# A change to a kernel

A Trainium2 kernel in Tile. Each change is traced through the code before it is run; then its result is given, and at the end why.

## The inputs

From the reference program:

~~~python
D_MODEL = 1024
BATCH = 1
SEQ = 256
DEPTH = 1
GLA_HEADS = 4
GLA_DK = 64
GLA_DV = 128
GLA_LOWRANK = 16
GLA_TAU = 16.0
GLA_CHUNK = 64
MOBA_HEADS = 8
MOBA_DH = 64
MOBA_BLOCK = 256
MOBA_TOPK = 3
MOBA_QCHUNK = 128
REL_BUCKETS = 32
REL_MAX_DIST = 128
MEM_LEN = 256
MEM_HEADS = 4
MEM_DH = 128
N_GROUPS = 4
EXPERTS_PER_GROUP = 8
N_EXPERTS = N_GROUPS * EXPERTS_PER_GROUP
TOPK_IN_GROUP = 2
D_EXPERT = 512
MOE_BLOCK = 128
EPS = 1e-6
GLA_QK = GLA_HEADS * GLA_DK
GLA_V = GLA_HEADS * GLA_DV
MOBA_W = MOBA_HEADS * MOBA_DH
MEM_W = MEM_HEADS * MEM_DH
IN_SPLITS = (GLA_QK, GLA_QK, GLA_V, GLA_V, GLA_LOWRANK, MOBA_W, MOBA_W, MOBA_W, D_MODEL, D_MODEL)
D_IN = sum(IN_SPLITS)
SPLIT_POINTS = tuple(sum(IN_SPLITS[:i + 1]) for i in range(len(IN_SPLITS) - 1))
DEPTH_2 = 2
DIFF_HEADS = 4
DIFF_HEAD_DIM = 64
DIFF_WIDTH = DIFF_HEADS * 2 * DIFF_HEAD_DIM
SB_HEADS = 8
SB_HEAD_DIM = 64
SB_WIDTH = SB_HEADS * SB_HEAD_DIM
IN_COLS = 3 * DIFF_WIDTH + 3 * SB_WIDTH + 2 * D_MODEL
def setup_inputs(seed=0):
    out = dict(first_inputs(seed))
    for name, value in second_inputs(seed + 1).items():
        if name != "x":
            out[name + "_2"] = value
    return out
def setup_inputs(seed=0):
    import zlib
    import numpy as np
    out = dict(_drawn_inputs(seed))
    spreads = {}
    factors = {'g_mem': 4.167,
     'g_cross': 3.888,
     'b_gate_2': 8.0,
     'diff_subln_2': 4.814,
     'norm_ffn_2': 3.074,
     'norm_final_2': 8.043,
     'g_moe': 3.242,
     'b_router_group': 8.0,
     'b_router_expert': 3.523}
    for name, (base, spread) in spreads.items():
        noise = np.random.default_rng([zlib.crc32(name.encode()), seed]).standard_normal(out[name].shape)
        drawn = base * np.exp(spread * noise) if base else spread * noise
        out[name] = __import__('jax').numpy.asarray(drawn.astype(out[name].dtype))
    for name, factor in factors.items():
        out[name] = (out[name] * factor).astype(out[name].dtype)
    return out
~~~

## The kernel

This version passes the check below. Parts that the changes do not touch are left out, as marked.

~~~python
import collections
import itertools
import math
from contextlib import ExitStack
import numpy as np
import concourse.bass as bass
import concourse.tile as tile
from concourse import mybir
from concourse._compat import with_exitstack
F32 = mybir.dt.float32
F32R = mybir.dt.float32r
I32 = mybir.dt.int32
AF = mybir.ActivationFunctionType
ALU = mybir.AluOpType
AX = mybir.AxisListType
P = 128
T = 256
NT = T // P
D = 1024
KD = D // P
KC = 2
RAW = 4
MOE_RAW = 9
LAG = 3
EPS = 1e-6
NEG = -1e30
BUCKET_FROM = [16, 19, 21, 24, 27, 31, 35, 40, 46, 52, 59, 67, 77, 87, 99, 113]
def _bucket(d):
    return d if d < 16 else 16 + sum(d >= b for b in BUCKET_FROM) - 1
def make_consts():
    i = np.arange(P)
    s, c = i[:, None], i[None, :]
    f = np.float32
    cols = {}
# ... lines 35 to 38 left out
    cols["ones"] = np.ones((P, P), f)
    cols["before"] = (s < c).astype(f)
    cols["kltq"] = (s < c).astype(f)
    cneg = np.where(c <= s, 0.0, NEG).astype(f)
# ... lines 43 to 47 left out
    cols["down_from"] = np.broadcast_to(64 - np.arange(32, dtype=f), (P, 32))
    cols["order"] = np.broadcast_to(np.arange(32, dtype=f), (P, 32))
    oh = np.zeros((P, 384), f)
    for j in range(384):
        if j <= 255:
            oh[_bucket(255 - j), j] = 1.0
        else:
            oh[32, j] = NEG
    cols["bucket"] = oh
# ... lines 57 to 63 left out
    where, at = {}, 0
# ... lines 65 to 69 left out
CONSTS, WHERE = make_consts()
@with_exitstack
def forward(ctx: ExitStack, tc: tile.TileContext, a: dict, out: bass.AP, dbg=None, upto=99):
    nc = tc.nc
    mm = nc.tensor.matmul
    const = ctx.enter_context(tc.tile_pool(name="const", bufs=1))
    big = ctx.enter_context(tc.tile_pool(name="big", bufs=1))
    wraw = ctx.enter_context(tc.tile_pool(name="wraw", bufs=RAW))
    whi = ctx.enter_context(tc.tile_pool(name="whi", bufs=4))
    wlo = ctx.enter_context(tc.tile_pool(name="wlo", bufs=4))
    tmp = ctx.enter_context(tc.tile_pool(name="tmp", bufs=2))
    gbp = ctx.enter_context(tc.tile_pool(name="gbp", bufs=1))
    sml = ctx.enter_context(tc.tile_pool(name="sml", bufs=3))
    psm = ctx.enter_context(tc.tile_pool(name="psm", bufs=4, space=bass.MemoryType.PSUM))
    pst = ctx.enter_context(tc.tile_pool(name="pst", bufs=2, space=bass.MemoryType.PSUM))
    psa = ctx.enter_context(tc.tile_pool(name="psa", bufs=2, space=bass.MemoryType.PSUM))
    dram = ctx.enter_context(tc.tile_pool(name="dram", bufs=1, space=bass.MemoryType.DRAM))
    def new(pool, shape, dt=F32, name="t", **kw):
        return pool.tile(shape, dt, name=name, tag=name, **kw)
    def bcast_rows(ap, n=P):
        return bass.AP(tensor=ap.tensor, offset=ap.offset, ap=[[0, n]] + [list(x) for x in ap.ap])
    x = new(big, [P, NT, D], name="x")
    ctab = new(const, [P, CONSTS.shape[1]], name="ctab")
    first = WHERE["tri16"][0] + P
    nc.scalar.dma_start(out=ctab[:, 0:first], in_=a["consts"][:, 0:first])
    for t in range(NT):
        nc.sync.dma_start(out=x[:, t], in_=a["x"][0, t * P:(t + 1) * P, :])
    def cst(name):
        at, n = WHERE[name]
        return ctab[:, at:at + n]
# ... lines 100 to 102 left out
    def rstd_of(ss, n, dim, name):
        v = new(sml, [P, 8], name="v_" + name)
        nc.vector.tensor_scalar(v[:, :n], ss, 1.0 / dim, EPS, op0=ALU.mult, op1=ALU.add)
        r = new(sml, [P, 8], name="r_" + name)
        nc.gpsimd.tensor_tensor(r[:, :n], v[:, :n], mhalf[:, :n], op=ALU.pow)
        return r
    def gain(ap, pool=gbp, eng=nc.sync):
        g = new(pool, [P, D], name="gain")
        eng.dma_start(out=g, in_=bcast_rows(ap))
        return g
    def split(pool, shape, name):
        return new(pool, shape, F32R, name=name + "h"), new(pool, shape, F32R, name=name + "l")
    def transpose_split(src, hi, lo, t, nk, scale=None):
        ps = new(pst, [P, 4, P], name="tp")
        for k in range(nk):
            nc.tensor.transpose(ps[:, k, :], src[:, k * P:(k + 1) * P], ident)
        h, l = hi[:, :, t * P:(t + 1) * P], lo[:, :, t * P:(t + 1) * P]
        if scale is None:
            nc.scalar.activation(h, ps[:, :nk], AF.Copy)
            nc.vector.tensor_sub(l, ps[:, :nk], h.bitcast(F32))
        else:
            nc.scalar.activation(h, ps[:, :nk], AF.Copy, scale=scale)
            nc.vector.scalar_tensor_tensor(l, ps[:, :nk], scale, h.bitcast(F32), op0=ALU.mult, op1=ALU.subtract)
    def new_h(pool=big, pre="h"):
        return [split(pool, [P, 4, T], pre + n) for n in "AB"]
    def slices(*halves):
        return [(h[0][:, k], h[1][:, k]) for h in halves for k in range(h[0].shape[1])]
    class Norm:
        def __init__(self, g, pool=big, pre="h"):
            self.g, self.h = g, new_h(pool, pre)
            self.ss = new(sml, [P, 2, NT], name="ss" + pre)
        def feed(self, src, t, half):
            hs = slice(half * 512, half * 512 + 512)
            xg = new(tmp, [P, 512], name="xg")
            nc.vector.tensor_mul(xg, src, self.g[:, hs])
            transpose_split(xg, *self.h[half], t, 4)
            sq = new(tmp, [P, 512], name="sq", bufs=1)
            nc.scalar.activation(sq, src, AF.Square, accum_out=self.ss[:, half, t:t + 1])
        def done(self):
            s2 = new(sml, [P, NT], name="s2")
            nc.vector.tensor_add(s2, self.ss[:, 0], self.ss[:, 1])
            self.r = rstd_of(s2, NT, D, "n")
            self.xs = slices(*self.h)
            return self
        def scale(self, t):
            return self.r[:, t:t + 1]
    def norm_rows(src, g, out):
        ss = new(sml, [P, 1], name="ss")
        nc.scalar.activation(out, src, AF.Square, accum_out=ss)
        r = rstd_of(ss, 1, D, "n")
        nc.vector.scalar_tensor_tensor(out, src, r[:, 0:1], g, op0=ALU.mult, op1=ALU.mult)
    def scaled(dst, src, r, eng):
        if eng == "s":
            nc.scalar.activation(dst, src, AF.Copy, scale=r)
        else:
            nc.vector.tensor_scalar(dst, src, r, None, op0=ALU.mult)
    PIN = "avp"
    def keep(ins, on=True):
        if on:
            tc.keep_in_program_order(ins)
        return ins
    def wload(parts, kc, n, raws=None):
        pool, tag = next(raws) if raws else (wraw, "raw")
        def view(v):
            return v if n == 512 else v.rearrange("p k n -> p (k n)")[:, 0:kc * n].rearrange("p (k n) -> p k n", n=n)
        raw = view(new(pool, [P, KC, 512], name=tag))
        at = 0
        for src in parts:
            w = src.shape[1]
            nc.sync.dma_start(out=raw[:, :kc, at:at + w], in_=src.rearrange("(k p) n -> p k n", p=P))
            at += w
        h = view(new(whi, [P, KC, 512], F32R, name="wh"))
        l = view(new(wlo, [P, KC, 512], F32R, name="wl"))
        keep(nc.scalar.activation(h[:, :kc], raw[:, :kc], AF.Copy), raws)
        keep(nc.vector.tensor_sub(l[:, :kc], raw[:, :kc], h[:, :kc].bitcast(F32)), raws and "v" in PIN)
        return h, l
    def dense(xs, parts, n, evac, tail=1):
        nk = len(xs)
        ps = [new(psm, [P, 512], name="mm") for _ in range(NT)]
        step = KC if n == 512 else nk
        chunks = [(k0, min(step, nk - k0)) for k0 in range(0, nk, step)]
        def go(t, k0, kc, wh, wl):
            for i, (part, ww) in enumerate(((0, wh), (1, wh), (0, wl))):
                for k in range(kc):
                    mm(ps[t][:, :n], xs[k0 + k][part][:, t * P:(t + 1) * P], ww[:, k, :n],
                       start=(k0 == 0 and i == 0 and k == 0), stop=(k0 + kc == nk and i == 2 and k == kc - 1))
        held = []
        for c, (k0, kc) in enumerate(chunks):
            ww = wload([p[k0 * P:(k0 + kc) * P, :] for p in parts], kc, n)
            if c < len(chunks) - tail:
                for t in range(NT):
                    go(t, k0, kc, *ww)
            else:
                held.append((k0, kc, *ww))
        for t in range(NT):
            for c in held:
                go(t, *c)
            evac(t, ps[t])
    def add_to_x(xs, W, then=None):
        for half in range(2):
            hs = slice(half * 512, (half + 1) * 512)
            def evac(t, ps):
                nc.vector.tensor_add(x[:, t, hs], x[:, t, hs], ps)
                if then:
                    then(x[:, t, hs], t, half)
            dense(xs, [W[:, hs]], 512, evac, tail=3 if half else 1)
    def dump(name, ap):
        if dbg is not None and name in dbg:
            nc.sync.dma_start(out=dbg[name], in_=ap)
    gmix = gain(a["g_mix"][0], eng=nc.gpsimd)
    nc.scalar.preload_act_table_set("natural_log_exp_and_others")
    n1 = Norm(gmix)
    for t in range(NT):
        for half in range(2):
# ... lines 217 to 224 left out
    mp = mix.enter_context(tc.tile_pool(name="mixp", bufs=1))
    wah, wa_l = wload([w_in[:, 1536:1536 + P]], KD, P)
    pt = new(psa, [P, 512], name="at")
    for i, (part, ww) in enumerate(((0, wah), (1, wah), (0, wa_l))):
        for k in range(KD):
            mm(pt[:, 0:T], ww[:, k], n1.xs[k][part], start=(i == 0 and k == 0), stop=(i == 2 and k == KD - 1))
    alT = new(mp, [16, T], name="alT")
    nc.vector.tensor_copy(alT, pt[0:16, 0:T])
    pl = new(psa, [P, NT, 256], name="at")
    la = new(mp, [P, NT, 256], name="la")
    for t in range(NT):
        mm(pl[:, t], alT[:, t * P:(t + 1) * P], wal, start=True, stop=True)
        nc.vector.scalar_tensor_tensor(la[:, t], pl[:, t], n1.scale(t), bal, op0=ALU.mult, op1=ALU.add)
    az = new(tmp, [P, 512], name="th").rearrange("p (t n) -> p t n", t=NT)
    nc.scalar.activation(az, la, AF.Abs)
    nc.scalar.activation(az, az, AF.Exp, scale=-1.0)
    nc.scalar.activation(az, az, AF.Ln, bias=1.0)
    nc.vector.scalar_tensor_tensor(la, la, 0.0, az, op0=ALU.min, op1=ALU.subtract)
    pbt = new(psa, [P, 2, T], name="at")
    for j in range(2):
        for t in range(NT):
# ... lines 246 to 254 left out
    nc.scalar.activation(d1, d1, AF.Exp, scale=-1.0)
    nc.scalar.activation(d2, d2, AF.Exp, scale=-1.0)
# ... lines 257 to 260 left out
    def evac(t, pp):
        qk = new(tmp, [P, 512], name="rows")
        scaled(qk, pp, n1.scale(t), "s")
        ps = new(pst, [P, 4, P], name="tp")
        for k in range(4):
            nc.tensor.transpose(ps[:, k, :], qk[:, k * P:(k + 1) * P], ident)
        ts = slice(t * P, (t + 1) * P)
        nc.vector.scalar_tensor_tensor(qe[:, :, ts], ps[:, 0:2], 0.125, qe[:, :, ts], op0=ALU.mult, op1=ALU.mult)
        nc.vector.tensor_mul(ke[:, :, ts], ke[:, :, ts], ps[:, 2:4])
        nc.vector.scalar_tensor_tensor(qi[:, :, ts], ps[:, 0:2], 0.125, qi[:, :, ts], op0=ALU.mult, op1=ALU.mult)
        nc.vector.tensor_mul(kd[:, :, ts], kd[:, :, ts], ps[:, 2:4])
# ... lines 272 to 280 left out
    bdram = dram.tile([8, 384], F32, name="bdram")
    nc.gpsimd.dma_start(out=bdram, in_=brow)
    rdram = dram.tile([P, 8 * 384], F32, name="rdram")
# ... lines 284 to 309 left out
    def rows_into(dst, nrm):
        return lambda t, ps: scaled(dst[:, t], ps, nrm.scale(t), "sv"[t])
# ... lines 312 to 316 left out
        rows = slice(c2 * 64, (c2 + 1) * 64)
# ... lines 318 to 332 left out
    def rows_T(dst, nrm, scale=1.0):
        def evac(t, pp):
            qm = new(tmp, [P, 512], name="rows")
            scaled(qm, pp, nrm.scale(t), "vs"[t])
            ps = new(pst, [P, 4, P], name="tp")
            for k in range(4):
                nc.tensor.transpose(ps[:, k, :], qm[:, k * P:(k + 1) * P], ident)
            nc.scalar.activation(dst[:, :, t * P:(t + 1) * P], ps, AF.Copy, scale=scale)
        return evac
# ... lines 342 to 367 left out
    for half in range(2):
        for t in range(NT):
            nmem.feed(mem[:, t, half * 512:half * 512 + 512], t, half)
    nmem.done()
    def softmax_scores(h, ps, qT, kT, rows, j):
        mm(ps[:, 0:256], qT[rows, j, P:2 * P], kT[rows, j, 0:256], start=True, stop=True)
        mm(ps[:, 256:384], qT[rows, j, 0:P], kT[rows, j, 0:P], start=True, stop=True)
# ... lines 375 to 377 left out
        rows = slice((h % 2) * 64, (h % 2) * 64 + 64)
# ... lines 379 to 385 left out
    def transpose_probs(p, name):
        ps = new(pst, [P, 512], name="tp")
        for b in range(3):
            nc.tensor.transpose(ps[:, b * P:(b + 1) * P], p[:, b * P:(b + 1) * P], ident)
        pT = new(tmp, [P, 3, P], name=name)
        nc.any.tensor_copy(pT, ps[:, 0:384].rearrange("p (b q) -> p b q", b=3))
        return pT
# ... lines 393 to 407 left out
    kTc = new(big, [P, 4, T], name="kTc")
    vc = new(big, [P, NT, 512], name="vc")
# ... lines 410 to 415 left out
    def gates(nrm, zg, W, base, bias=None):
        for i in range(4):
            def evac(t, ps):
                dst = zg[:, i // 2, t, (i % 2) * 512:(i % 2) * 512 + 512]
                if bias is None:
                    scaled(dst, ps, nrm.scale(t), "s")
                else:
                    nc.vector.scalar_tensor_tensor(dst, ps, nrm.scale(t), bias[:, i * 512:(i + 1) * 512], op0=ALU.mult, op1=ALU.add)
            dense(nrm.xs, [W[:, base + 512 * i:base + 512 * (i + 1)]], 512, evac)
    def gate_tanh(zg):
        for i in range(2):
            nc.scalar.activation(zg[:, i], zg[:, i], AF.Tanh, scale=0.5)
    def merge(pool, zg, o1, o2, names, W1, W2, Wout, then):
        for half in range(2):
            hs = slice(half * 512, (half + 1) * 512)
            def evac(t, ps):
                nc.vector.scalar_tensor_tensor(zg[:, 0, t, hs], zg[:, 0, t, hs], 1.0, ps, op0=ALU.add, op1=ALU.mult)
            dense(slices(o1), [W1[:, hs]], 512, evac)
        halves = []
        for half in range(2):
# ... lines 436 to 438 left out
            def evac(t, ps):
                nc.vector.scalar_tensor_tensor(zg[:, 1, t, hs], zg[:, 1, t, hs], 1.0, ps, op0=ALU.add, op1=ALU.mult)
                nc.vector.tensor_add(zg[:, 0, t, hs], zg[:, 0, t, hs], zg[:, 1, t, hs])
                transpose_split(zg[:, 0, t, hs], *m, t, 4, scale=0.5)
# ... lines 443 to 459 left out
    rowp = rawstack.enter_context(tc.tile_pool(name="rowp", bufs=1, reuse_waits="tile"))
    moeraw = rawstack.enter_context(tc.tile_pool(name="moeraw", bufs=MOE_RAW, reuse_waits="tile"))
    def finish():
        for t in range(NT):
            nc.sync.dma_start(out=out[0, t * P:(t + 1) * P, :], in_=x[:, t])
    if upto <= 1:
        return finish()
    with tc.tile_pool(name="crossp", bufs=1, reuse_waits="tile") as cp:
# ... lines 468 to 502 left out
        hTf = [new(big, [P, 4, T], F32R, name=n).bitcast(F32) for n in ("hAh", "hBh")]
        def feed_moe(src, t, half):
            hs = slice(half * 512, half * 512 + 512)
            nc.vector.tensor_mul(xgm[:, t, hs], src, gmoe[:, hs])
            ps = new(pst, [P, 4, P], name="tp")
            for k in range(4):
                nc.tensor.transpose(ps[:, k, :], xgm[:, t, half * 512 + k * P:half * 512 + (k + 1) * P], ident)
            nc.scalar.copy(hTf[half][:, :, t * P:(t + 1) * P], ps)
            sq = new(tmp, [P, 512], name="sq", bufs=1)
            nc.scalar.activation(sq, src, AF.Square, accum_out=ssm[:, half, t:t + 1])
# ... lines 513 to 522 left out
        rm = rstd_of(ss, NT, D, "m")
# ... lines 524 to 537 left out
    mp = moe.enter_context(tc.tile_pool(name="moep", bufs=1, reuse_waits="tile"))
    mp2 = moe.enter_context(tc.tile_pool(name="moep2", bufs=1, reuse_waits="tile"))
    raws = itertools.cycle([(wraw, "raw")] * RAW + [(moeraw, "raw")] * MOE_RAW
                           + [(big, n) for n in ("kTc", "vc", "hBl", "hAl")] + [(gbp, "gain")]
                           + [(big, n) for n in ("hAh", "hBh")])
    def s3(name, n):
        return new(mp, [P, NT, n], name=name)
    def b3(v, n):
        return v.to_broadcast([P, NT, n])
    counting = new(rowp, [P, 2, P], F32R, name="counting")
    before, ones = counting[:, 0], counting[:, 1]
    nc.gpsimd.tensor_copy(before, cst("before"))
    nc.gpsimd.tensor_copy(ones, cst("ones"))
    def each(v):
        return v.rearrange("p t (g o) -> p t g o", o=1).to_broadcast([P, NT, 4, 8])
    def by_group(v):
        return v.rearrange("p t (g e) -> p t g e", g=4)
    tt, stt = nc.vector.tensor_tensor, nc.vector.scalar_tensor_tensor
    order, down_from = cst("order"), cst("down_from")
    def first_max(v, n, name, op=ALU.is_equal):
        m, at, mi, oh = s3("m" + name, 1), s3("at" + name, n), s3("mi" + name, 1), s3("oh" + name, n)
        nc.vector.tensor_reduce(m, v, axis=AX.X, op=ALU.max)
        for t in range(NT):
            stt(at[:, t], v[:, t], m[:, t], down_from[:, 0:n], op0=ALU.is_equal, op1=ALU.mult)
        nc.vector.tensor_reduce(mi, at, axis=AX.X, op=ALU.max)
        tt(oh, at, b3(mi, n), op=op)
        return m, oh
    gm, others = first_max(lg[:, :, 0:4], 4, "g", ALU.not_equal)
    em = s3("em", 32)
    stt(by_group(em), each(others), NEG, by_group(lg[:, :, 4:36]), op0=ALU.mult, op1=ALU.add)
    m1, oh1 = first_max(em, 32, "a")
    em2 = s3("em2", 32)
    stt(em2, oh1, -3e38, em, op0=ALU.mult, op1=ALU.add)
    m2, oh2 = first_max(em2, 32, "b")
    am = new(mp, [P, NT, 32], F32R, name="am")
    tt(am, oh1, oh2, op=ALU.add)
    pk = new(psa, [P, NT, 32], name="at")
    mm(pk[:, 0], before, am[:, 0], start=True, stop=True)
    mm(pk[:, 1], before, am[:, 1], start=True, stop=False)
    mm(pk[:, 1], ones, am[:, 0], start=False, stop=True)
    key = s3("key", 32)
    stt(key, am.bitcast(F32), -1000.0, pk, op0=ALU.mult, op1=ALU.add)
    xs2 = [new(mp, [P, KD, 3, 2, 32], F32R, name="xs%d" % i) for i in range(2)]
    hs2 = [new(mp, [P, 4, 3, 2, 32], F32R, name="hs%d" % i) for i in range(2)]
    for v in xs2 + hs2:
        nc.gpsimd.memset(v[:, :, 1].bitcast(F32), 0.0)
    comb = cst("comb")
    slots = cst("slots")
    wg, wu, wd = a["w_exp_gate"][0], a["w_exp_up"][0], a["w_exp_down"][0]
    sels, Yg, sT = {}, {}, {}
    UNITS = [(1 + 2 * u, 2 + 2 * u) for u in range(15)] + [(31,)]
    agenda, clock = collections.defaultdict(list), [0]
    def at(n, fn, *args):
        if n <= 0:
            fn(*args)
        else:
            agenda[clock[0] + n].append((fn, args))
    def tick():
        clock[0] += 1
        for fn, args in agenda.pop(clock[0], ()):
            fn(*args)
    def flush():
        while agenda:
            tick()
    def gather(u, first, step, lag):
        n = sum(len(v) for v in UNITS[u:u + 2])
        e0 = UNITS[u][0]
        sel = sels[u] = new(mp2, [P, NT, 4, 32], F32R, name="sel")
        if n < 4:
            nc.gpsimd.memset(sel[:, :, n:].bitcast(F32), 0.0)
        tt(sel[:, :, 0:n], key[:, :, e0:e0 + n].rearrange("p t (e o) -> p t e o", o=1).to_broadcast([P, NT, n, 32]),
           slots[:, None, None, :].to_broadcast([P, NT, n, 32]), op=ALU.is_equal)
        def piece(k0):
            ps = new(pst, [P, 2, 2, 2, 2, 32], name="tp")
            for k in range(2):
                for half in range(2):
                    for t in range(NT):
                        mm(ps[:, k, :, :, half].rearrange("p u e r -> p (u e) r"), hr[half][:, t, (k0 + k) * P:(k0 + k + 1) * P],
                           sel[:, t], start=(t == 0), stop=(t == NT - 1))
            at(lag, read, k0, ps)
        def read(k0, ps):
            for i in range(2):
                keep(nc.scalar.copy(xs2[i][:, k0:k0 + 2, 0::2].rearrange("p k e d r -> p k e (d r)"),
                               ps[:, :, i].rearrange("p k e d r -> p k e (d r)")))
        for i in range(4):
            at(first + step * i, piece, 2 * i)
    gather(0, 0, 0, 0)
    h0 = new(mp, [P, NT, 512], name="Y", bufs=2)
    hT0 = new(mp, [P, 4, T], name="Y", bufs=2)
    def expert0(acc, lhs, W, nk):
        for k0 in range(0, nk, KC):
            pool, tag = next(raws)
            raw = new(pool, [P, KC, 512], name=tag)
            nc.sync.dma_start(out=raw, in_=W[k0 * P:(k0 + KC) * P, :].rearrange("(k p) n -> p k n", p=P))
            for t in range(NT):
                for k in range(KC):
                    mm(acc[t], lhs(k0 + k, t), raw[:, k], start=(k0 + k == 0), stop=(k0 + k == nk - 1))
                yield
    def rows0(k, t):
        return hTf[k // 4][:, k % 4, t * P:(t + 1) * P]
    def run(side):
        for _ in side:
            pass
    g0 = [new(psm, [P, 512], name="mm") for _ in range(NT)]
    run(expert0(g0, rows0, wg[0], KD))
    for t in range(NT):
        nc.scalar.activation(h0[:, t], g0[t], AF.Sigmoid, scale=rm[:, t:t + 1])
        stt(h0[:, t], g0[t], rm[:, t:t + 1], h0[:, t], op0=ALU.mult, op1=ALU.mult)
    def up0():
        u0 = [new(psa, [P, 512], name="at") for _ in range(NT)]
        yield from expert0(u0, rows0, wu[0], KD)
        for t in range(NT):
            stt(h0[:, t], u0[t], rm[:, t:t + 1], h0[:, t], op0=ALU.mult, op1=ALU.mult)
            ps = new(pst, [P, 4, P], name="tp")
            for k in range(4):
                nc.tensor.transpose(ps[:, k, :], h0[:, t, k * P:(k + 1) * P], ident)
            nc.scalar.copy(hT0[:, :, t * P:(t + 1) * P], ps)
    def down0():
        for half in range(2):
            hs = slice(half * 512, (half + 1) * 512)
            py = [new(psa, [P, 512], name="at") for _ in range(NT)]
            yield from expert0(py, lambda k, t: hT0[:, k, t * P:(t + 1) * P], wd[0, :, hs], 4)
            for t in range(NT):
                stt(x[:, t, hs], py[t], wt[:, t, 0:1], x[:, t, hs], op0=ALU.mult, op1=ALU.add)
    ge, gs, pg = s3("ge", 4), s3("gs", 1), s3("pg", 1)
    tt(ge, lg[:, :, 0:4], b3(gm, 4), op=ALU.subtract)
    nc.scalar.activation(ge, ge, AF.Exp)
    nc.vector.tensor_reduce(gs, ge, axis=AX.X, op=ALU.add)
    nc.vector.reciprocal(pg, gs)
    e2, den = s3("e2", 1), s3("den", 1)
    tt(e2, m2, m1, op=ALU.subtract)
    nc.scalar.activation(e2, e2, AF.Exp)
    nc.vector.tensor_scalar(den, e2, 1.0, None, op0=ALU.add)
    nc.vector.reciprocal(den, den)
    tt(den, den, pg, op=ALU.mult)
    tt(e2, e2, den, op=ALU.mult)
    wt = s3("wt", 32)
    tt(wt, oh1, b3(den, 32), op=ALU.mult)
    tt(oh2, oh2, b3(e2, 32), op=ALU.mult)
    tt(wt, wt, oh2, op=ALU.add)
    ids = new(mp, [1, 17], I32, name="ids")
    wodram = dram.tile([16, T], F32, name="wodram")
    iddram = dram.tile([17], I32, name="iddram")
    def past_slots():
        wo = s3("wo", 32)
        stt(wo, key, -968.0, wt, op0=ALU.is_ge, op1=ALU.mult)
        pc = new(psa, [P, 512], name="at")
        for t in range(NT):
            mm(pc[0:32, 0:1], am.bitcast(F32)[:, t], cst("ones")[:, 0:1], start=(t == 0), stop=(t == NT - 1))
        fl = new(mp, [32, 1], name="fl")
        nc.vector.tensor_scalar(fl, pc[0:32, 0:1], 32.5, None, op0=ALU.is_ge)
        nc.vector.memset(fl[0:1], 0.0)
        mm(pc[0:32, 1:2], cst("before")[0:32, 0:32], fl, start=True, stop=True)
        pos = new(mp, [32, 1], name="pos")
        nc.vector.tensor_copy(pos, pc[0:32, 1:2])
        pick = new(mp, [32, 16], name="pick")
        nc.vector.tensor_scalar(pick, order[0:32, 0:16], pos, fl, op0=ALU.is_equal, op1=ALU.mult)
        mm(pc[0:1, 16:32], cst("index")[0:32], pick, start=True, stop=True)
        mm(pc[0:1, 32:33], fl, cst("ones")[0:32, 0:1], start=True, stop=True)
        nc.vector.tensor_copy(ids, pc[0:1, 16:33])
        pw = new(pst, [P, 512], name="tp")
        for t in range(NT):
            nc.tensor.transpose(pw[0:32, t * P:(t + 1) * P], wo[:, t], ident)
        woT = new(tmp, [P, 512], name="xg")[0:32, 0:T]
        nc.vector.tensor_copy(woT, pw[0:32, 0:T])
        mm(pc[0:16, 128:128 + T], pick, woT, start=True, stop=True)
        wos = new(tmp, [P, 512], name="xg")[0:16, 0:T]
        nc.vector.tensor_copy(wos, pc[0:16, 128:128 + T])
        nc.gpsimd.dma_start(out=wodram, in_=wos)
        nc.gpsimd.dma_start(out=iddram.rearrange("(o n) -> o n", o=1), in_=ids)
    chunks = itertools.count()
    past_slots()
    def stream(acc, xf, W, nk, e, col, last, held=None):
        for k0 in range(0, nk, KC):
            ww = wload([W[k0 * P:(k0 + KC) * P, col:col + 512]], KC, 512, raws)
            def go(k0=k0, ww=ww):
                for i in range(2):
                    for k in range(KC):
                        keep(mm(acc, xf[:, k0 + k, e * 64:e * 64 + P], ww[i][:, k],
                                start=(e == 0 and k0 == 0 and i == 0 and k == 0),
                                stop=(e == last and k0 + KC == nk and i == 1 and k == KC - 1)))
            if held is None:
                go()
            else:
                held.append(go)
            tick()
    def flat(v):
        return v.rearrange("p k a b c -> p k (a b c)")
    def weights(u):
        ex = UNITS[u]
        n = len(ex)
        sel = sels[u - u % 2][:, :, u % 2 * 2:u % 2 * 2 + 2]
        selw = new(mp2, [P, NT, 2, 2, 32], name="selw")
        if n < 2:
            nc.gpsimd.memset(selw, 0.0)
        for d in range(2):
            nc.gpsimd.tensor_tensor(selw[:, :, 0:n, d], sel[:, :, 0:n].bitcast(F32),
                                    wt[:, :, ex[0]:ex[0] + n].rearrange("p t (e o) -> p t e o", o=1).to_broadcast([P, NT, n, 32]),
                                    op=ALU.mult)
        ps = new(psm, [P, 512], name="mm")
        def turn():
            for t in range(NT):
                nc.tensor.transpose(ps[:, t * P:(t + 1) * P], selw[:, t].rearrange("p e d r -> p (e d r)"), ident)
            at(LAG, read)
        def read():
            sT[u] = new(mp, [P, T], name="selT", bufs=4)
            keep(nc.scalar.copy(sT[u], ps[:, 0:T]))
        at(2, turn)
    def up(u):
        xf, ex = flat(xs2[u % 2]), UNITS[u]
        hs = hs2[u % 2]
        G, U = new(psm, [P, 512], name="mm"), new(psm, [P, 512], name="mm")
        at(2, weights, u)
        for e, x_ in enumerate(ex):
            stream(G, xf, wg[x_], KD, e, 0, len(ex) - 1)
            stream(U, xf, wu[x_], KD, e, 0, len(ex) - 1)
        gu = [new(tmp, [P, 512], name="rows") for _ in range(2)]
        ps = new(psm, [P, 2, 4, 64], name="mm")
        def read(i, v):
            keep(nc.scalar.copy(gu[i], v))
            for k in range(4):
                keep(mm(ps[:, i, k], gu[i][:, k * P:(k + 1) * P], comb, start=True, stop=True))
        def hidden():
            hid = new(mp2, [P, 4, 64], name="hid")
            keep(nc.scalar.activation(hid, ps[:, 0], AF.Sigmoid))
            keep(nc.vector.tensor_mul(hid, hid, ps[:, 0]))
            keep(nc.vector.tensor_mul(hid, hid, ps[:, 1]))
            hv = hid.rearrange("p k (e r) -> p k e r", e=2)
            keep(nc.scalar.copy(hs[:, :, 0::2, 0], hv))
            keep(tt(hs[:, :, 0::2, 1], hv, hs[:, :, 0::2, 0].bitcast(F32), op=ALU.subtract))
        at(LAG - 4, read, 0, G)
        at(LAG, read, 1, U)
        at(LAG + 2, hidden)
    def down(u, before=None):
        Y = [new(psa, [P, 512], name="at") for _ in range(2)]
        ex = UNITS[u]
        held = [] if before else None
        for e, x_ in enumerate(ex):
            for half in range(2):
                stream(Y[half], flat(hs2[u % 2]), wd[x_], 4, e, half * 512, len(ex) - 1, held)
        if before:
            flush()
            before()
            for go in held:
                go()
        Yg[u] = new(mp, [P, 2, 512], name="Y", bufs=2)
        for half in range(2):
            at(LAG - 2 + 2 * half, lambda *v: keep(nc.scalar.copy(*v)), Yg[u][:, half], Y[half])
    def scatter(units, first, step, lag, then=None):
        def piece(t, half):
            hs = slice(half * 512, (half + 1) * 512)
            ps = new(pst, [P, 512], name="tp")
            for i, u in enumerate(units):
                mm(ps, sT[u][:, t * P:(t + 1) * P], Yg[u][:, half], start=(i == 0), stop=(i == len(units) - 1))
            at(lag, read, t, half, hs, ps)
        def read(t, half, hs, ps):
            keep(nc.vector.tensor_add(x[:, t, hs], x[:, t, hs], ps))
            if then:
                then(t, half)
        for t in range(NT):
            for half in range(2):
                at(first + step * (2 * t + half), piece, t, half)
    def overflow():
        n = nc.values_load(ids[0:1, 16:17], min_val=0, max_val=15)
        hTo = [new(big, [P, 4, T], F32R, name=v).bitcast(F32) for v in ("hAh", "hBh")]
        hh = new(big, [P, 4, T], F32R, name="hAl").bitcast(F32)
        with tc.For_i(0, n, 1) as i:
            idt = new(mp, [1, 1], I32, name="idt")
            nc.sync.dma_start(out=idt, in_=iddram[bass.ds(i, 1)].rearrange("(o n) -> o n", o=1))
            for t in range(NT):
                for half in range(2):
                    hs = slice(half * 512, half * 512 + 512)
                    row = new(tmp, [P, 512], name="xg")
                    nc.vector.tensor_add(row, hr[0][:, t, hs].bitcast(F32), hr[1][:, t, hs].bitcast(F32))
                    ps = new(pst, [P, 4, P], name="tp")
                    for k in range(4):
                        nc.tensor.transpose(ps[:, k, :], row[:, k * P:(k + 1) * P], ident)
                    nc.scalar.copy(hTo[half][:, :, t * P:(t + 1) * P], ps)
            wot = new(mp, [P, NT], name="wot")
            nc.sync.dma_start(out=wot, in_=wodram[bass.ds(i, 1)].rearrange("o (t p) -> p (o t)", p=P))
            e = nc.values_load(idt[0:1, 0:1], min_val=0, max_val=31)
            for j in range(4):
                js = slice(j * P, (j + 1) * P)
                pg_, pu_ = new(psm, [P, 512], name="mm"), new(psm, [P, 512], name="mm")
                for ps, W in ((pg_, wg), (pu_, wu)):
                    ww = new(wraw, [P, KD, P], name="raw")
                    nc.sync.dma_start(out=ww, in_=W[bass.ds(e, 1), :, js].rearrange("o (k p) n -> p (o k) n", p=P))
                    for k in range(KD):
                        mm(ps[:, 0:T], ww[:, k], hTo[k // 4][:, k % 4], start=(k == 0), stop=(k == KD - 1))
                sg = new(tmp, [P, 512], name="th")
                nc.scalar.activation(sg[:, 0:T], pg_[:, 0:T], AF.Sigmoid)
                nc.vector.tensor_mul(sg[:, 0:T], sg[:, 0:T], pg_[:, 0:T])
                nc.vector.tensor_mul(hh[:, j], sg[:, 0:T], pu_[:, 0:T])
            for half in range(2):
                hsl = slice(half * 512, (half + 1) * 512)
                py = [new(psm, [P, 512], name="mm") for _ in range(NT)]
                for k0 in range(0, 4, KC):
                    ww = new(wraw, [P, KC, 512], name="raw")
                    nc.sync.dma_start(out=ww, in_=wd[bass.ds(e, 1), k0 * P:(k0 + KC) * P, hsl].rearrange("o (k p) n -> p (o k) n", p=P))
                    for t in range(NT):
                        for k in range(KC):
                            mm(py[t], hh[:, k0 + k, t * P:(t + 1) * P], ww[:, k], start=(k0 + k == 0), stop=(k0 + k == 3))
                for t in range(NT):
                    stt(x[:, t, hsl], py[t], wot[:, t:t + 1], x[:, t, hsl], op0=ALU.mult, op1=ALU.add)
    def spread(side, n):
        if next(side, at) is not at and n:
            at(1, spread, side, n - 1)
    last = len(UNITS) - 1
    for u in range(last + 1):
        if u < 2:
            spread((up0, down0)[u](), 99)
        up(u)
        if u % 2 and u < last:
            gather(u + 1, 1, 2, 3)
        if u:
            down(u - 1)
            if u % 2 == 0:
                scatter([u - 2, u - 1], LAG + 2, 3, 2)
    down(last, overflow)
    flush()
    gf, g12 = gain(a["g_final"]), new(mp, [P, D], name="xs0")
    nc.sync.dma_start(out=g12, in_=bcast_rows(a["norm_attn_2"][0]))
    nc.vector.tensor_mul(g12, g12, gf)
    n3 = Norm(g12)
    ss2 = new(sml, [P, 2, NT], name="ss2")
    def feed3(t, half):
        hs = slice(half * 512, half * 512 + 512)
        n3.feed(x[:, t, hs], t, half)
        nc.vector.tensor_mul(x[:, t, hs], x[:, t, hs], gf[:, hs])
        sq = new(tmp, [P, 512], name="sq", bufs=1)
        nc.scalar.activation(sq, x[:, t, hs], AF.Square, accum_out=ss2[:, half, t:t + 1])
# ... lines 869 to 886 left out
    def heads8(v):
        return v.rearrange("p (h d) -> p h d", h=8)
    def layer(l, nrm, nxt):
        lam_init = 0.8 - 0.6 * math.exp(-0.3 * l)
        W = a["w_in_2"][l]
        tc.keep_in_program_order(nc.scalar.preload_act_table_set("natural_log_exp_and_others"))
        with tc.tile_pool(name="attp%d" % l, bufs=1, reuse_waits="tile") as ap:
            lp = new(ap, [P, 4, 64], name="lp")
# ... lines 895 to 897 left out
            nlam = new(ap, [P, 2], name="nlam")
            nc.vector.tensor_reduce(nlam, lq, axis=AX.X, op=ALU.add)
            nc.scalar.activation(nlam, nlam, AF.Exp)
            nc.vector.tensor_sub(nlam[:, 0:1], nlam[:, 1:2], nlam[:, 0:1])
            nc.vector.tensor_scalar(nlam[:, 0:1], nlam[:, 0:1], -lam_init, None, op0=ALU.add)
            sub = new(ap, [P, P], name="sub")
            nc.gpsimd.dma_start(out=sub, in_=bcast_rows(a["diff_subln_2"][l]))
            nc.vector.tensor_scalar(sub, sub, 1.0 - lam_init, None, op0=ALU.mult)
            bg = new(ap, [P, 2 * D], name="bg")
            nc.gpsimd.dma_start(out=bg, in_=bcast_rows(a["b_gate_2"][l]))
            def to_T(src, dst, t, scale=1.0):
                ps = new(pst, [P, 4, P], name="tp")
                for k in range(4):
                    nc.tensor.transpose(ps[:, k, :], src[:, k * P:(k + 1) * P], ident)
                nc.scalar.activation(dst[:, :, t * P:(t + 1) * P], ps, AF.Copy, scale=scale)
            qkT = [new(ap, [P, 4, T], name=n) for n in ("dqT", "dkT")]
            for i in range(2):
                def evac(t, ps):
                    ra, rb_ = new(tmp, [P, 512], name="rows"), new(tmp, [P, 512], name="th")
                    src, a8, b8, r = heads8(ps), heads8(ra), heads8(rb_), nrm.scale(t)
                    def times(o, v, c):
                        nc.vector.scalar_tensor_tensor(o, v, r, c.to_broadcast(list(o.shape)), op0=ALU.mult, op1=ALU.mult)
                    times(a8, src, ct[:, t:t + 1])
                    times(b8[:, :, 0:32], src[:, :, 32:64], snt[:, t:t + 1, 0:32])
                    times(b8[:, :, 32:64], src[:, :, 0:32], snt[:, t:t + 1, 32:64])
                    nc.vector.tensor_add(ra, ra, rb_)
                    to_T(ra, qkT[i], t, scale=0.125 if i == 0 else 1.0)
# ... lines 925 to 973 left out
            def diag(v):
                return v.rearrange("p (b q) -> p b q", b=3)[:, 0::2]
# ... lines 976 to 1008 left out
        F = Wf.shape[1] // 2
        NF = F // P
        with tc.tile_pool(name="ffnp%d" % l, bufs=1, reuse_waits="tile") as fp:
            gT = split(fp, [P, NF, T], "gT")
            for b in range(F // 256):
                def evac(t, ps):
                    sg = new(tmp, [P, 512], name="rows")[:, 0:256]
                    r = n5.scale(t)
                    nc.scalar.activation(sg, ps[:, 0:256], AF.Sigmoid, scale=r)
                    nc.vector.scalar_tensor_tensor(sg, ps[:, 0:256], r, sg, op0=ALU.mult, op1=ALU.mult)
                    nc.vector.scalar_tensor_tensor(sg, ps[:, 256:512], r, sg, op0=ALU.mult, op1=ALU.mult)
                    transpose_split(sg, gT[0][:, 2 * b:2 * b + 2], gT[1][:, 2 * b:2 * b + 2], t, 2)
# ... lines 1021 to 1028 left out
    class Last:
        def __init__(self):
            self.g = gain(a["norm_final_2"])
            self.ss = new(sml, [P, 2, NT], name="ssl")
        def feed(self, src, t, half):
            sq = new(tmp, [P, 512], name="sq", bufs=1)
            nc.scalar.activation(sq, src, AF.Square, accum_out=self.ss[:, half, t:t + 1])
            nc.vector.tensor_mul(src, src, self.g[:, half * 512:half * 512 + 512])
            if half:
                s2 = new(sml, [P, 1], name="sl2")
                nc.vector.tensor_add(s2, self.ss[:, 0, t:t + 1], self.ss[:, 1, t:t + 1])
                r = rstd_of(s2, 1, D, "l")
                nc.vector.tensor_scalar(x[:, t], x[:, t], r[:, 0:1], None, op0=ALU.mult)
                nc.sync.dma_start(out=out[0, t * P:(t + 1) * P, :], in_=x[:, t])
        def done(self):
            return None
    layer(1, n4, Last)
_INS = ['x', 'mem', 'g_mem', 'rel_bias', 'g_mix', 'w_in', 'w_alpha_up', 'b_alpha', 'g_gla_head', 'w_proj_gla',
# ... lines 1047 to 1050 left out
def kernel(**inputs):
# ... lines 1052 to 1055 left out
    for name in _INS + ["consts"]:
        v = CONSTS if name == "consts" else np.ascontiguousarray(inputs[name])
        arrays[f"in_{name}_dram"] = v
        args[name] = nc.dram_tensor(f"in_{name}_dram", v.shape, mybir.dt.from_np(v.dtype), kind="ExternalInput").ap()
    out = nc.dram_tensor("out_dram", (1, T, D), F32, kind="ExternalOutput").ap()
# ... lines 1061 to 1065 left out
~~~

## The check

Each version is built for the chip and then run in the instruction-level simulator with its race detector on. The run must end, and the outputs must be finite and agree with the reference within bounds. A version can fail by a data race, a semaphore race, a deadlock, NaN or inf, wrong values, a read of memory that it has not written, or a refusal by the build. The simulator fills memory that was never written with NaN and refuses most reads of bytes that still belong to an earlier tile. Tile gives a tile its slot at its first write; tiles of one tag take their slots in the order in which the code first writes them, while other ready work may be reordered; a deadlock over slots is found when the kernel is built.

## Change 1, to the kernel above

~~~diff
--- before.py
+++ after.py
@@ -1,4 +1,5 @@
 import collections
+import functools
 import itertools
 import math
 from contextlib import ExitStack
@@ -22,6 +23,7 @@
 RAW = 4
 MOE_RAW = 9
 LAG = 3
+E0_FIRST = 5
 EPS = 1e-6
 NEG = -1e30
 BUCKET_FROM = [16, 19, 21, 24, 27, 31, 35, 40, 46, 52, 59, 67, 77, 87, 99, 113]
@@ -156,26 +158,26 @@
             nc.scalar.activation(dst, src, AF.Copy, scale=r)
         else:
             nc.vector.tensor_scalar(dst, src, r, None, op0=ALU.mult)
-    PIN = "avp"
-    def keep(ins, on=True):
-        if on:
-            tc.keep_in_program_order(ins)
-        return ins
-    def wload(parts, kc, n, raws=None):
-        pool, tag = next(raws) if raws else (wraw, "raw")
-        def view(v):
-            return v if n == 512 else v.rearrange("p k n -> p (k n)")[:, 0:kc * n].rearrange("p (k n) -> p k n", n=n)
-        raw = view(new(pool, [P, KC, 512], name=tag))
+    def keep(ins):
+        return tc.keep_in_program_order(ins)
+    def chunk(pool, tag, kc, n, dt=F32):
+        v = new(pool, [P, KC, 512], dt, name=tag)
+        return v if n == 512 else v.rearrange("p k n -> p (k n)")[:, 0:kc * n].rearrange("p (k n) -> p k n", n=n)
+    def load(parts, kc, n, pool=wraw, tag="raw"):
+        raw = chunk(pool, tag, kc, n)
         at = 0
         for src in parts:
             w = src.shape[1]
             nc.sync.dma_start(out=raw[:, :kc, at:at + w], in_=src.rearrange("(k p) n -> p k n", p=P))
             at += w
-        h = view(new(whi, [P, KC, 512], F32R, name="wh"))
-        l = view(new(wlo, [P, KC, 512], F32R, name="wl"))
-        keep(nc.scalar.activation(h[:, :kc], raw[:, :kc], AF.Copy), raws)
-        keep(nc.vector.tensor_sub(l[:, :kc], raw[:, :kc], h[:, :kc].bitcast(F32)), raws and "v" in PIN)
+        return raw
+    def halves(raw, kc, n, order=lambda ins: ins):
+        h, l = chunk(whi, "wh", kc, n, F32R), chunk(wlo, "wl", kc, n, F32R)
+        order(nc.scalar.activation(h[:, :kc], raw[:, :kc], AF.Copy))
+        order(nc.vector.tensor_sub(l[:, :kc], raw[:, :kc], h[:, :kc].bitcast(F32)))
         return h, l
+    def wload(parts, kc, n):
+        return halves(load(parts, kc, n), kc, n)
     def dense(xs, parts, n, evac, tail=1):
         nk = len(xs)
         ps = [new(psm, [P, 512], name="mm") for _ in range(NT)]
@@ -624,41 +626,40 @@
     gather(0, 0, 0, 0)
     h0 = new(mp, [P, NT, 512], name="Y", bufs=2)
     hT0 = new(mp, [P, 4, T], name="Y", bufs=2)
-    def expert0(acc, lhs, W, nk):
-        for k0 in range(0, nk, KC):
-            pool, tag = next(raws)
-            raw = new(pool, [P, KC, 512], name=tag)
-            nc.sync.dma_start(out=raw, in_=W[k0 * P:(k0 + KC) * P, :].rearrange("(k p) n -> p k n", p=P))
-            for t in range(NT):
-                for k in range(KC):
-                    mm(acc[t], lhs(k0 + k, t), raw[:, k], start=(k0 + k == 0), stop=(k0 + k == nk - 1))
-                yield
-    def rows0(k, t):
-        return hTf[k // 4][:, k % 4, t * P:(t + 1) * P]
-    def run(side):
-        for _ in side:
-            pass
-    g0 = [new(psm, [P, 512], name="mm") for _ in range(NT)]
-    run(expert0(g0, rows0, wg[0], KD))
-    for t in range(NT):
-        nc.scalar.activation(h0[:, t], g0[t], AF.Sigmoid, scale=rm[:, t:t + 1])
-        stt(h0[:, t], g0[t], rm[:, t:t + 1], h0[:, t], op0=ALU.mult, op1=ALU.mult)
-    def up0():
-        u0 = [new(psa, [P, 512], name="at") for _ in range(NT)]
-        yield from expert0(u0, rows0, wu[0], KD)
-        for t in range(NT):
-            stt(h0[:, t], u0[t], rm[:, t:t + 1], h0[:, t], op0=ALU.mult, op1=ALU.mult)
+    def expert0():
+        def product(lhs, W, nk):
+            acc = [new(psa, [P, 512], name="at") for _ in range(NT)]
+            for k0 in range(0, nk, KC):
+                raw = load([W[k0 * P:(k0 + KC) * P, :]], KC, 512, *next(raws))
+                for t in range(NT):
+                    for k in range(KC):
+                        mm(acc[t], lhs(k0 + k, t), raw[:, k], start=(k0 + k == 0), stop=(k0 + k == nk - 1))
+                    yield
+            return acc
+        def rows(k, t):
+            return hTf[k // 4][:, k % 4, t * P:(t + 1) * P]
+        acc = yield from product(rows, wg[0], KD)
+        for t in range(NT):
+            nc.scalar.activation(h0[:, t], acc[t], AF.Sigmoid, scale=rm[:, t:t + 1])
+            stt(h0[:, t], acc[t], rm[:, t:t + 1], h0[:, t], op0=ALU.mult, op1=ALU.mult)
+        acc = yield from product(rows, wu[0], KD)
+        for t in range(NT):
+            stt(h0[:, t], acc[t], rm[:, t:t + 1], h0[:, t], op0=ALU.mult, op1=ALU.mult)
+        yield
+        for t in range(NT):
             ps = new(pst, [P, 4, P], name="tp")
             for k in range(4):
                 nc.tensor.transpose(ps[:, k, :], h0[:, t, k * P:(k + 1) * P], ident)
             nc.scalar.copy(hT0[:, :, t * P:(t + 1) * P], ps)
-    def down0():
+        yield
         for half in range(2):
             hs = slice(half * 512, (half + 1) * 512)
-            py = [new(psa, [P, 512], name="at") for _ in range(NT)]
-            yield from expert0(py, lambda k, t: hT0[:, k, t * P:(t + 1) * P], wd[0, :, hs], 4)
+            acc = yield from product(lambda k, t: hT0[:, k, t * P:(t + 1) * P], wd[0, :, hs], 4)
             for t in range(NT):
-                stt(x[:, t, hs], py[t], wt[:, t, 0:1], x[:, t, hs], op0=ALU.mult, op1=ALU.add)
+                stt(x[:, t, hs], acc[t], wt[:, t, 0:1], x[:, t, hs], op0=ALU.mult, op1=ALU.add)
+    side = expert0()
+    for _ in range(E0_FIRST):
+        next(side)
     ge, gs, pg = s3("ge", 4), s3("gs", 1), s3("pg", 1)
     tt(ge, lg[:, :, 0:4], b3(gm, 4), op=ALU.subtract)
     nc.scalar.activation(ge, ge, AF.Exp)
@@ -681,7 +682,7 @@
     def past_slots():
         wo = s3("wo", 32)
         stt(wo, key, -968.0, wt, op0=ALU.is_ge, op1=ALU.mult)
-        pc = new(psa, [P, 512], name="at")
+        pc = new(psm, [P, 512], name="mm")
         for t in range(NT):
             mm(pc[0:32, 0:1], am.bitcast(F32)[:, t], cst("ones")[:, 0:1], start=(t == 0), stop=(t == NT - 1))
         fl = new(mp, [32, 1], name="fl")
@@ -705,21 +706,18 @@
         nc.vector.tensor_copy(wos, pc[0:16, 128:128 + T])
         nc.gpsimd.dma_start(out=wodram, in_=wos)
         nc.gpsimd.dma_start(out=iddram.rearrange("(o n) -> o n", o=1), in_=ids)
-    chunks = itertools.count()
     past_slots()
-    def stream(acc, xf, W, nk, e, col, last, held=None):
-        for k0 in range(0, nk, KC):
-            ww = wload([W[k0 * P:(k0 + KC) * P, col:col + 512]], KC, 512, raws)
-            def go(k0=k0, ww=ww):
-                for i in range(2):
-                    for k in range(KC):
-                        keep(mm(acc, xf[:, k0 + k, e * 64:e * 64 + P], ww[i][:, k],
-                                start=(e == 0 and k0 == 0 and i == 0 and k == 0),
-                                stop=(e == last and k0 + KC == nk and i == 1 and k == KC - 1)))
-            if held is None:
-                go()
-            else:
-                held.append(go)
+    def parts(xf, e, nk, last, acc, W, col):
+        def go(k0, ww):
+            for i in range(2):
+                for k in range(KC):
+                    keep(mm(acc, xf[:, k0 + k, e * 64:e * 64 + P], ww[i][:, k],
+                            start=(e == 0 and k0 == 0 and i == 0 and k == 0),
+                            stop=(e == last and k0 + KC == nk and i == 1 and k == KC - 1)))
+        return [(W[k0 * P:(k0 + KC) * P, col:col + 512], functools.partial(go, k0)) for k0 in range(0, nk, KC)]
+    def stream(chunks, raw=None):
+        for i, (src, go) in enumerate(chunks):
+            go(halves(raw[i] if raw else load([src], KC, 512, *next(raws)), KC, 512, keep))
             tick()
     def flat(v):
         return v.rearrange("p k a b c -> p k (a b c)")
@@ -749,8 +747,8 @@
         G, U = new(psm, [P, 512], name="mm"), new(psm, [P, 512], name="mm")
         at(2, weights, u)
         for e, x_ in enumerate(ex):
-            stream(G, xf, wg[x_], KD, e, 0, len(ex) - 1)
-            stream(U, xf, wu[x_], KD, e, 0, len(ex) - 1)
+            stream(parts(xf, e, KD, len(ex) - 1, G, wg[x_], 0))
+            stream(parts(xf, e, KD, len(ex) - 1, U, wu[x_], 0))
         gu = [new(tmp, [P, 512], name="rows") for _ in range(2)]
         ps = new(psm, [P, 2, 4, 64], name="mm")
         def read(i, v):
@@ -768,21 +766,17 @@
         at(LAG - 4, read, 0, G)
         at(LAG, read, 1, U)
         at(LAG + 2, hidden)
-    def down(u, before=None):
-        Y = [new(psa, [P, 512], name="at") for _ in range(2)]
-        ex = UNITS[u]
-        held = [] if before else None
-        for e, x_ in enumerate(ex):
-            for half in range(2):
-                stream(Y[half], flat(hs2[u % 2]), wd[x_], 4, e, half * 512, len(ex) - 1, held)
-        if before:
-            flush()
-            before()
-            for go in held:
-                go()
+    def down(u, raw=None):
+        Y, chunks = down_chunks(u)
+        stream(chunks, raw)
         Yg[u] = new(mp, [P, 2, 512], name="Y", bufs=2)
         for half in range(2):
             at(LAG - 2 + 2 * half, lambda *v: keep(nc.scalar.copy(*v)), Yg[u][:, half], Y[half])
+    def down_chunks(u):
+        Y = [new(psa, [P, 512], name="at") for _ in range(2)]
+        ex = UNITS[u]
+        return Y, [c for e, x_ in enumerate(ex) for half in range(2)
+                   for c in parts(flat(hs2[u % 2]), e, 4, len(ex) - 1, Y[half], wd[x_], half * 512)]
     def scatter(units, first, step, lag, then=None):
         def piece(t, half):
             hs = slice(half * 512, (half + 1) * 512)
@@ -794,9 +788,9 @@
             keep(nc.vector.tensor_add(x[:, t, hs], x[:, t, hs], ps))
             if then:
                 then(t, half)
-        for t in range(NT):
-            for half in range(2):
-                at(first + step * (2 * t + half), piece, t, half)
+        for half in range(2):
+            for t in range(NT):
+                at(first + step * (2 * half + t), piece, t, half)
     def overflow():
         n = nc.values_load(ids[0:1, 16:17], min_val=0, max_val=15)
         hTo = [new(big, [P, 4, T], F32R, name=v).bitcast(F32) for v in ("hAh", "hBh")]
@@ -839,13 +833,12 @@
                             mm(py[t], hh[:, k0 + k, t * P:(t + 1) * P], ww[:, k], start=(k0 + k == 0), stop=(k0 + k == 3))
                 for t in range(NT):
                     stt(x[:, t, hsl], py[t], wot[:, t:t + 1], x[:, t, hsl], op0=ALU.mult, op1=ALU.add)
-    def spread(side, n):
-        if next(side, at) is not at and n:
-            at(1, spread, side, n - 1)
+    def spread(side):
+        if next(side, at) is not at:
+            at(1, spread, side)
     last = len(UNITS) - 1
-    for u in range(last + 1):
-        if u < 2:
-            spread((up0, down0)[u](), 99)
+    spread(side)
+    for u in range(last):
         up(u)
         if u % 2 and u < last:
             gather(u + 1, 1, 2, 3)
@@ -853,7 +846,13 @@
             down(u - 1)
             if u % 2 == 0:
                 scatter([u - 2, u - 1], LAG + 2, 3, 2)
-    down(last, overflow)
+    up(last)
+    held = iter([(moeraw, "raw")] * MOE_RAW + [(big, "kTc"), (big, "vc"), (big, "hBl")])
+    tails = [(u, [load([wd[x_][k0 * P:(k0 + KC) * P, half * 512:half * 512 + 512]], KC, 512, *next(held))
+                  for x_ in UNITS[u] for half in range(2) for k0 in range(0, 4, KC)]) for u in (last - 1, last)]
+    overflow()
+    for v in tails:
+        down(*v)
     flush()
     gf, g12 = gain(a["g_final"]), new(mp, [P, D], name="xs0")
     nc.sync.dma_start(out=g12, in_=bcast_rows(a["norm_attn_2"][0]))
~~~

### Trace

**Step 1. The hunks in order.**
- `functools` import, `E0_FIRST = 5`.
- `wload` splits into `load` (raw tile) and `halves` ("wh"/"wl", 4 slots each).
- `expert0` becomes one generator, with all accumulators on `psa` "at" (2 slots). Five steps run before the router weights.
- `pc` moves from `psa` to `psm` "mm" (4 slots).
- `stream` becomes `parts` plus `stream`, and `up` calls them.
- `down` takes preloaded raws and loses its `flush()`/`before()`.
- `scatter` swaps its loop nest.
- `spread` loses its count.
- Tail: `up(last)`, 12 preloads into moeraw×9, kTc, vc, hBl, then `overflow()`, both downs, `flush()`.

The callers of `scatter` after `feed3` are left out.

**Step 2. The helpers.** `load(..., *next(raws))` passes (pool, tag) in the declared order. In the stream both split instructions were pinned before (`raws`, and `"v" in PIN`) and `keep` pins both now; `dense` pins none in either version. The `parts` flags and slices equal the old `go`. `keep` returns the result of `keep_in_program_order`; the printed callers discard it. The arithmetic is unchanged.

**Step 3. Generator timing.** `product` yields once per (k0, t): 8 for gate, 8 for up, 4 per down half.
- Nexts 1–5 run early, next 6 runs at clock 0, and next n runs at tick n−6.
- Next 9 (tick 3) reads the gate accumulators. Next 17 (tick 11) reads the up accumulators.
- Next 18 (tick 12) runs the transposes. Nexts 19–22 are half 0; next 23 (tick 17) reads it; next 27 (tick 21) reads half 1 and ends.

`up(0)` covers ticks 1–16 and `up(1)` ticks 17–32. `down(0)` first writes "at" after tick 32, when expert 0 holds no slot. Within expert 0 each `acc` pair is read in the code before the next pair is written. `pk` was consumed by `key` earlier.

**Step 4. Does `past_slots` collide with the open gate group?** The gate accumulators hold both "at" slots across `past_slots()`, so a `pc` on "at" would block. The line `pc = new(psm, ...)` closes that. `pc` is fully read before G and U of `up(0)`, and its columns end at 384 of 512. `wt` is defined before next 23 reads it. `pk` and `pc` are separate tiles from the accumulators, so their `start=True` does not clear the gate banks.

**Step 5. `hTf` against the raw cycle.** The cycle has 4+9+4+1+2 = 20 entries, with hAh and hBh as draws 19 and 20. The last `rows` read is next 16 at tick 10. Draws by then: expert 0 makes 8 and the stream makes 10, for 18. Draw 19 is the stream chunk after tick 10, written after the last read in code order. `h0` and `hT0` ("Y", 2 slots) are finished at tick 21, before `Yg[0]` near tick 41. No tile is retaken early.

**Step 6. The clock at the tail.** Each two-expert `up` gives 16 ticks and each `down` gives 8.
- u=0 ends at 16, u=1 at 40, and each later u adds 24, so u=14 ends at 16+14·24 = 352.
- At 352, `scatter([12,13], 5, 3, 2)` books pieces at 357, 360, 363, 366 and reads at 359, 362, 365, 368.
- `hidden` of unit 14 was booked at 344+5 = 349 and has run.
- `up(15)` has one expert and 8 ticks, ending at C = 360. `weights(15)` runs at 354, `turn` at 356, its read at 359.
- At C, `at(LAG - 4, read, 0, G)` runs at once. `read(1, U)` is booked for 363 and `hidden` for 365.

In the old code `down(14)` ticked 8 times and `flush()` ran before `overflow`. That flush is gone, so `overflow()` is traced at clock 360 with an agenda still pending.

**Step 7. What stays live across `overflow`.** `psm` "mm" tiles at C:
- G(15): read by `read(0)`, so released.
- `ps` of `weights(15)`: read at 359, so released.
- U(15): written, with its reader booked for 363, after the loop.
- `ps` of `up(15)`: `ps[:, 0]` is written by `read(0)`; `ps[:, 1]` and `hidden` come after the loop.

Two of four slots are held. The loop body needs `pg_` and `pu_` together, then two `py`. Each pair is read before the next pair is written, so two free slots suffice.

`pst` "tp" (2 slots): the piece at 360 wrote its `ps`, and its read is at 362, after the loop. The piece at 357 was read at 359. One slot is free, and each loop `ps` is read by `nc.scalar.copy` before the next, so the body runs serially on one slot.

`psa`: `Y` of unit 13 was copied at 353 and 355, and the loop uses no "at". "rows": `gu[0]` is consumed and `gu[1]` is unwritten. The counts fit exactly, with nothing spare on "mm".

**Step 8. The preloads.** Unit 14 needs 2·2·2 = 8 chunks and unit 15 needs 4, for 12, matching 9+3 entries of `held`. The list order (expert, half, k0) equals that of `down_chunks`. The last earlier moeraw, kTc, vc and hBl tiles were consumed by `halves` straight after their loads, so all 12 slots are obtainable. The loop takes `wraw` "raw", hAh, hBh and hAl, none of which is held. The old version also held 4 "wh" and 4 "wl" tiles across the same loop, which agrees with counting by slots; the closing fact is the 12-for-12 count.

**Step 9. Are `hs2` reads after their writes?**
- `down(14)` reads `hs2[0]`, written at 349, and ticks 361–368.
- These ticks fire `read(1, U)` at 363 and `hidden` at 365, writing `hs2[1]`.
- `down(15)` starts after 368, so it reads unit 15's hidden values and not unit 13's.
- Its `Y` slots: `Yg[14]` copies are booked at 369 and 371. `down(15)` writes `Y[0]` in chunk 0, traced before tick 369, into a slot freed only by a pinned ScalarE copy.

Does this cycle? The ScalarE order is wh(c0), copy0 at 369, wh(c1), wh(c2), copy1 at 371. The matmuls of c0 need a free "at" slot, which copy0 frees after the last matmuls of `down(14)`, earlier on TensorE. c2 writes `Y[1]` and needs copy1, which sits behind wh(c2). wh(c2) needs a "wh" slot, held by chunks three or four back, whose matmuls precede it. No wait points backward.

**Step 10. The "Y" tag.** `Yg[14]` is first written at 369 and needs the slot of `Yg[12]`, last read by the piece at 366. `Yg[15]` is written at 373. "selT" holds units 12–15 in 4 slots. In the main loop, pieces fall at +5, 8, 11, 14 in either nest order, and the next `Yg` is written at +25. The swapped nest changes only which (t, half) comes first; a `then` keyed on that order would be in lines left out. `feed3` writes separate columns per (t, half).

**Step 11. `x` around the loop.** Three scatter adds into `x` now follow the overflow adds. All are additions into `x` on VectorE, tracked on one tile, so only rounding order changes.

**Step 12. Forecast.** No certain fault appears. The riskiest new access is the dynamic loop running while U(15), the combine `ps` and one scatter `ps` hold PSUM slots. Step 7 closes it by count: `read(0, G)` at `LAG - 4` and the 359 reads leave two "mm" slots and one "tp" slot. A slot deadlock at build remains the most likely failure if the loop cannot work at that margin. The version is expected to pass.

Verdict before the run: it passes the check (chance of passing: 62 in 100).

### Result

The version deadlocked.

~~~text
DeadlockException: Deadlock detected!
Tile tp_7188 (needed by I-7172, BassTileLoopBlock from kernel.py::798) is waiting for a slot of tag 'tp' (without tag= or offset=, a tile's tag is its name) of pool 'pst' (bufs=2); only 1 of that tag's slots is held (by tp_7120), but this control-flow block can't start until as many are free as its body uses.
Tile gain_8787 (needed by I-8788, InstDMACopy from kernel.py::113) is waiting for a slot of tag 'gain' (without tag= or offset=, a tile's tag is its name) of pool 'gbp' (bufs=1); all of that tag's slots are held by gain_7496.
If the tiles on a line above must be live at the same time, raise bufs= for their tag or give some of them another tag.
  line 1060, in kernel: with tile.TileContext(nc) as tc:
~~~

## Trying a fix

The loop block I-7172 in `overflow` cannot start: its body uses both `pst` "tp" slots (tp_7188 is one of its tiles), and tp_7120 holds one. At clock 360 the second piece of `scatter([12, 13], 5, 3, 2)` writes a "tp" tile whose read is booked for 362. The change replaced `down(last, overflow)`, which called `flush()` first, by a bare `overflow()`, so that read is traced behind the loop, and the loop waits for the slot. Step 7 wrongly took one free slot as enough. U(15) and the combine `ps` hold two "mm" slots in the same way. The wait for gain_7496 is likely a consequence, behind the blocked loop. A repair can trace the booked readers before the loop; a third "tp" slot would not free the "mm" ones.

~~~diff
--- before.py
+++ after.py
@@ -851,4 +851,5 @@
     tails = [(u, [load([wd[x_][k0 * P:(k0 + KC) * P, half * 512:half * 512 + 512]], KC, 512, *next(held))
                   for x_ in UNITS[u] for half in range(2) for k0 in range(0, 4, KC)]) for u in (last - 1, last)]
+    flush()
     overflow()
     for v in tails:
~~~

The flush runs ticks 361 to 368: the scatter pieces at 363 and 366, all their reads, `read(1, U)` and `hidden`. No "tp" or "mm" tile then crosses the loop, as before the change, while the 12 preloads still do, in tags the body never uses. `down(14)` then ends at 376, its copies fall at 377 and 379, and step 9's order holds. The remaining risks are preloads pending across the loop and a fault in left-out lines that the deadlock hid. Chance of passing: 85 in 100.

The patched version passed the check.

The run confirms that the build and the check pass with the readers traced ahead of the loop; the patched version was not run on a chip. Whether "mm" alone would have blocked is untested, and "likely" for gain_7496 guesses at left-out lines. "in tags the body never uses" is loose: `wraw` shares the tag name "raw", in another pool. The patch cures the fault and keeps the preloads; ticks 361 to 368 no longer interleave with `down(14)`.

## Why change 1 failed

The deciding rule comes from the message: a control-flow block starts only when as many slots of a tag are free as its body uses, however briefly each tile lives. Before the change, `down` ran `flush()` ahead of `before()`, so the agenda was empty and no booked reader stood behind the loop. Without it, the loop waits for a slot whose release waits for the loop.

On a chip. The build stops while the instructions are being ordered, so no program exists and nothing reaches a chip.

The trace in hindsight. Step 6 saw that the flush was gone, and its clock recounts correctly. Step 7 found the held tile and then cleared it: "One slot is free, and each loop `ps` is read by `nc.scalar.copy` before the next, so the body runs serially on one slot." It assumed unchecked that a dynamic loop takes slots one tile at a time, as unrolled code does.

The printed code gave a warning. The old `down` called `flush()` directly before `before()`, so the loop had started with no "tp" tile live, and the reader at 362 could not move ahead of the loop's writes to `x`. Step 12 named this as the likeliest failure yet closed it "by count".

Step 7's "two free slots suffice" for "mm" rests on the same assumption. Step 8 cited the four "wh" and four "wl" tiles held across the old loop as agreeing with counting by slots, but the loop body uses neither tag, so they were no evidence for it. The message does not name "mm", and the patched version empties both tags at once, so no run shows whether "mm" would block once "tp" is freed.

To carry over. When a change moves a `For_i` block or removes a `flush()` before it, list for each tag the body uses the tiles written before the loop and read after it. Then compare the slots left free with the number that the body uses. One such tile on a two-slot tag blocked the loop here, although the body reads each of its tiles before writing the next.
